# A change to a kernel

A Trainium2 kernel in raw Bass. Each change is traced through the code before it is run; then its result is given, and at the end why.

## The inputs

From the reference program:

~~~python
D_MODEL = 1024
BATCH = 1
SEQ = 256
DEPTH = 2
DEC_BATCH = 1
DEC_SEQ = 64
PAST_LEN = 512
CHUNK = 64
Q_BLOCK = 128
N_MIXERS = 2
N_DIFF_LAYERS = (DEPTH + 1) // 2
N_FOX_LAYERS = DEPTH // 2
DIFF_HEADS = 8
DIFF_HD = D_MODEL // (2 * DIFF_HEADS)
FOX_HEADS = 16
FOX_HD = D_MODEL // FOX_HEADS
N_GROUPS = 4
EXPERTS_PER_GROUP = 4
N_EXPERTS = N_GROUPS * EXPERTS_PER_GROUP
TOP_K_IN_GROUP = 2
D_EXPERT = 512
EPS = 1e-6
NEG_INF = -1e30
kernel_name = 'hybrid_diff_fox_hmoe_stream_step'
~~~

The reference program's inputs, by name, type and shape:

~~~text
x_prompt: float32 [1, 256, 1024]
x_sample: float32 [1, 64, 1024]
cache_diff_k: float32 [1, 1, 512, 8, 128]
cache_diff_v: float32 [1, 1, 512, 8, 128]
cache_fox_k: float32 [1, 1, 512, 16, 64]
cache_fox_v: float32 [1, 1, 512, 16, 64]
cache_fox_logf: float32 [1, 1, 512, 16]
norm_mix: float32 [2, 1024]
norm_ffn: float32 [2, 1024]
diff_w_in: float32 [1, 1024, 3072]
diff_w_out: float32 [1, 1024, 1024]
diff_q_norm: float32 [1, 64]
diff_k_norm: float32 [1, 64]
diff_lambda_q1: float32 [1, 64]
diff_lambda_k1: float32 [1, 64]
diff_lambda_q2: float32 [1, 64]
diff_lambda_k2: float32 [1, 64]
diff_subln: float32 [1, 128]
fox_w_in: float32 [1, 1024, 4112]
fox_b_f: float32 [1, 16]
fox_w_out: float32 [1, 1024, 1024]
fox_q_norm: float32 [1, 64]
fox_k_norm: float32 [1, 64]
moe_w_group: float32 [2, 1024, 4]
moe_b_group: float32 [2, 4]
moe_w_expert: float32 [2, 1024, 16]
moe_b_expert: float32 [2, 16]
moe_w_gate: float32 [2, 16, 1024, 512]
moe_w_up: float32 [2, 16, 1024, 512]
moe_w_down: float32 [2, 16, 512, 1024]
~~~

## The kernel

This version passes the check below. Parts that the changes do not touch are left out, as marked.

~~~python
from contextlib import ExitStack
import math
import numpy as np
import concourse.bass as bass
from concourse import mybir
F32 = mybir.dt.float32
F32R = mybir.dt.float32r
I32 = mybir.dt.int32
ALU = mybir.AluOpType
ACT = mybir.ActivationFunctionType
AX = mybir.AxisListType.X
P = 128
D = 1024
SEQ, DEC, PAST = 256, 64, 512
TILES = 3
TOK = TILES * P
KB = D // P
HD = 64
PAIRS = D // P
FOX_HEADS = 16
GROUPS, PER_GROUP, EXPERTS = 4, 4, 16
F = 512
EPS = 1e-6
SCALE = HD ** -0.5
CHUNK = 64
CAP = 128
LAMBDA_INIT = 0.8 - 0.6 * math.exp(0.0)
ROWS = [128, 128, 64]
PTILES = PAST // P
RAW, HI = 6, 4
UNIT = 2048
PER_LOOP = 2 * 3 * PER_GROUP
IN_BLOCKS = [6, 8]
OUT_BLOCKS = D // F
BASE_IN, BASE_OUT, BASE_MOE = [0, 0], [0, 0], [0, 0]
# ... lines 36 to 39 left out
    BASE_MOE[_l] = BASE_OUT[_l] + 2 * OUT_BLOCKS
    _n = BASE_MOE[_l] + GROUPS * PER_LOOP
UNITS = _n
ORDER = [("g", 0), ("u", 0), ("g", 1), ("u", 1), ("d", 0), ("g", 2), ("u", 2), ("d", 1),
         ("g", 3), ("u", 3), ("d", 2), ("d", 3)]
C_ID, C_IOTA, C_TRI, C_BEFORE, C_AFTER, C_ONE = (i * P for i in range(6))
C_VALID = 6 * P
C_PRIO = C_VALID + TILES
C_WIDTH = C_PRIO + 4 + 1
KEYS = [128, 256, 576]
BCOL = [0, 128, 384]
BIAS = 960
# ... lines 52 to 72 left out
    def __init__(self, base, i, g=0):
        n = base + i
        self.slot, self.hslot, self.static = n % RAW, n % HI, n
        self.n = g * PER_LOOP + n
        self.arrivals = g * (16 * PER_LOOP // RAW) + 16 * (n // RAW + 1)
def build(nc, A):
    with ExitStack() as ctx:
        S = lambda name: ctx.enter_context(nc.semaphore(name))
        start = (nc.sbuf_base + 63) // 32 * 32
        at = [start]
        def sb(name, shape, dt=F32, offset=None):
            size = (int(np.prod(shape[1:])) * 4 + 31) // 32 * 32
            if offset is None:
                offset = at[0]
                at[0] += size
            return nc.alloc_sbuf_tensor_at(name, shape, dt, offset=offset)
# ... lines 89 to 94 left out
        ident = cst[:, C_ID:C_ID + P]
        iota = cst[:, C_IOTA:C_IOTA + P]
        tri = cst[:, C_TRI:C_TRI + P]
        before = cst[:, C_BEFORE:C_BEFORE + P]
        after = cst[:, C_AFTER:C_AFTER + P]
# ... lines 100 to 121 left out
        hT_hi = sb("hT_hi", [P, KB, TOK], F32R, offset=region)
        hT_lo = sb("hT_lo", [P, KB, TOK], F32R, offset=region + 12288)
# ... lines 124 to 162 left out
        xT_hi = sb("xT_hi", [P, KB, P], F32R)
        xT_lo = sb("xT_lo", [P, KB, P], F32R)
        pick = sb("pick", [P, TILES, P], F32R)
        pickT = sb("pickT", [P, TILES, P], F32R)
        act_g = sb("act_g", [P, F])
        hid = sb("hid", [P, F])
        hidT_hi = sb("hidT_hi", [P, 4, P], F32R)
        hidT_lo = sb("hidT_lo", [P, 4, P], F32R)
        y_hi = sb("y_hi", [P, D], F32R)
        y_lo = sb("y_lo", [P, D], F32R)
# ... lines 173 to 178 left out
        slot_gate = sb("slot_gate", [P, 4])
# ... lines 180 to 183 left out
        def rt(*shape):
            n = int(np.prod(shape))
            ap = r_[:, rcol[0]:rcol[0] + n]
            rcol[0] += n
            if len(shape) == 2:
                ap = ap.rearrange("p (a b) -> p a b", a=shape[0])
            return ap
# ... lines 191 to 196 left out
        ps = ctx.enter_context(nc.psum_tensor("ps", [P, 8, 512], F32))
        raw_ready = [S(f"raw_ready{i}") for i in range(RAW)]
        hi_ready, lo_ready, units_used = S("hi_ready"), S("lo_ready"), S("units_used")
# ... lines 200 to 204 left out
        chain = {"dve": 0, "pool": 0}
        def link(eng, which, ins):
            chain[which] += 1
            s = dve_chain if which == "dve" else pool_chain
            ins.then_inc(s, 1)
            eng.wait_ge(s, chain[which])
        per_layer = dict(
            sq0=3, rstd0=1, h_ready0=3, tr0=6, hi0=6, lo0=6, proj_done=12, qk_sq=12, qk_ms=12, qk_r=4, qk_n1=12,
# ... lines 213 to 218 left out
            routed=1, pos_copied=4, pick_ready=4, gathered=8, slot_done=4, x_hi=8, x_lo=8, silu_done=16, hid_done=16,
            hT_done=16, hT_hi=16, hT_lo=16, y_hi=8, y_lo=8, back_done=24, x_added=24)
        L = {name: S(name) for name in per_layer}
        BEFORE = [{name: l * n for name, n in per_layer.items()} for l in range(2)]
        OV = [{name: S(f"{name}{l}") for name in ("flag_ready", "over_load", "over_used", "over_act", "over_hid", "over_tr",
# ... lines 224 to 227 left out
        W_IN = [A["diff_w_in"][0], A["fox_w_in"][0]]
        W_OUT = [A["diff_w_out"][0], A["fox_w_out"][0]]
        K_CACHE = [A["cache_diff_k"].rearrange("a b s h d -> (a b s) (h d)"), A["cache_fox_k"].rearrange("a b s h d -> (a b s) (h d)")]
        V_CACHE = [A["cache_diff_v"].rearrange("a b s h d -> (a b s) (h d)"), A["cache_fox_v"].rearrange("a b s h d -> (a b s) (h d)")]
        K_OUT = [[A[n].rearrange("a b s h d -> (a b s) (h d)") for n in ("new_diff_k_prompt", "new_diff_k_sample")],
                 [A[n].rearrange("a b s h d -> (a b s) (h d)") for n in ("new_fox_k_prompt", "new_fox_k_sample")]]
        V_OUT = [[A[n].rearrange("a b s h d -> (a b s) (h d)") for n in ("new_diff_v_prompt", "new_diff_v_sample")],
# ... lines 235 to 237 left out
        def token_rows(prompt, sample, t):
            return prompt[t * P:(t + 1) * P, :] if t < 2 else sample[0:DEC, :]
        def items():
            for j in range(3 * PAIRS):
                yield j, j // 3, j % 3
        def in_kind(b):
            return "qqkkvvgg"[b]
        def acc(b, t):
            return ps[:, 3 * (b % 2) + t, :]
        def src_proj(w, b, half):
            return w[half * 512:(half + 1) * 512, b * F:(b + 1) * F].rearrange("(k p) n -> p k n", p=P)
        def src_moe(l, e, kind, half):
            name = {"g": "moe_w_gate", "u": "moe_w_up", "d": "moe_w_down"}[kind]
            w = A[name][l]
            w = w[bass.ds(e, 1), :, :]
            n = 512 if kind != "d" else 256
            return w[:, half * n:(half + 1) * n, :].rearrange("e (k p) n -> p (e k) n", p=P)
        def wait_sum(eng, B, name, base, b, t):
            if t < TILES - 1:
                eng.wait_ge(L[name], B[name] + 2 * b + t + 1)
            else:
                eng.wait_ge(units_used, Unit(base, 2 * b + 1).n + 1)
        def raw_view(slot, kind):
            return w_raw[:, slot, :].rearrange("p (k n) -> p k n", n=F if kind != "d" else D)
        block = ctx.enter_context(nc.Block())
        @block.sync
        def _(sp):
# ... lines 265 to 267 left out
            sp.dma_start(gain[:, 0, :], A["norm_mix"][0, :].partition_broadcast(P)).then_inc(gain_loaded[0][0], 16)
            def load_unit(U, kind, src):
                if U.static >= RAW:
                    sp.wait_ge(units_used, U.n - RAW + 1)
                sp.dma_start(raw_view(U.slot, kind), src).then_inc(raw_ready[U.slot], 16)
            def moe_group(l, g):
                for m, (kind, e) in enumerate(ORDER):
                    for half in range(2):
                        load_unit(Unit(BASE_MOE[l], 2 * m + half, g), kind, src_moe(l, g * PER_GROUP + e, kind, half))
            for l in range(2):
# ... lines 278 to 283 left out
                with sp.Fori(0, GROUPS - 1) as g:
                    moe_group(l, g)
                moe_group(l, GROUPS - 1)
# ... lines 287 to 292 left out
                with sp.If(flag_v > 0):
                    with sp.Fori(0, EXPERTS) as e:
                        for t in range(TILES):
                            for j, (kind, half) in enumerate([("g", 0), ("g", 1), ("u", 0), ("u", 1), ("d", 0), ("d", 1)]):
                                sp.wait_ge(OV[l]["over_used"], e * 18 + 6 * t + j + 1)
                                sp.dma_start(over_w[:, :].rearrange("p (k n) -> p k n", n=F if kind != "d" else D),
                                             src_moe(l, e, kind, half)).then_inc(OV[l]["over_load"], 16)
                    sp.wait_ge(OV[l]["over_x"], EXPERTS * TILES)
            sp.wait_ge(L["x_added"], 2 * 6 * GROUPS)
            for t in range(TILES):
                sp.dma_start(token_rows(A["y_prompt"][0], A["y_sample"][0], t), x[0:ROWS[t], t, :]).then_inc(stores_done, 16)
            sp.wait_ge(stores_done, 16 * TILES)
        @block.gpsimd
        def _(pool):
# ... lines 307 to 329 left out
            def rms(B, squares, done):
                pool.wait_ge(L[squares], B[squares] + TILES)
                link(pool, "pool", pool.tensor_scalar(mean, ss, 1.0 / D, EPS, ALU.mult, ALU.add))
                pool.tensor_tensor(rstd, mean, neghalf[:, 0:TILES], ALU.pow).then_inc(L[done], 1)
            for l in range(2):
                B = BEFORE[l]
# ... lines 336 to 345 left out
                def load_pair(p):
                    cols = slice(p * P, (p + 1) * P)
                    if p >= 2:
                        pool.wait_ge(L["past_tr"], B["past_tr"] + p - 1)
                    pool.dma_start(k_past[:, p % 2, :, :], K_CACHE[l][:, cols].rearrange("(i p) n -> p i n", p=P)).then_inc(L[f"k_loaded{p % 2}"], 16)
                    if p >= 2:
                        pool.wait_ge(L["pv_done"], B["pv_done"] + 3 * (p - 2) + 3)
                    pool.dma_start(v_past[:, p % 2, :, :], V_CACHE[l][:, cols].rearrange("(i p) n -> p i n", p=P)).then_inc(L[f"v_loaded{p % 2}"], 16)
# ... lines 354 to 408 left out
        def _(act):
            A_ = nc.scalar.activation
            def split_hi(U):
                act.wait_ge(raw_ready[U.slot], U.arrivals)
                if U.static >= HI:
                    act.wait_ge(units_used, U.n - HI + 1)
                A_(w_hi[:, U.hslot, :], w_raw[:, U.slot, :], ACT.Copy).then_inc(hi_ready, 1)
            def split_slab(base, k, g=0):
                for half in range(2):
                    split_hi(Unit(base, 2 * k + half, g))
            split_slab(0, 0)
            split_slab(0, 1)
            for l in range(2):
                B = BEFORE[l]
# ... lines 423 to 477 left out
                def past_keys(p):
                    act.wait_ge(L["past_tr"], B["past_tr"] + p + 1)
                    A_(kT_past[:, p % 2, :], ps[:, 5, :], ACT.Copy).then_inc(L["past_ev"], 1)
                def exps(j, t):
                    act.wait_ge(L["neg_done"], B["neg_done"] + j + 1)
                    n = KEYS[t]
                    for c in range(2 if t < 2 else 1):
                        s = probs[:, j % 3, c * n:(c + 1) * n]
                        ins = A_(s, s, ACT.Exp, bias=nmx[:, j % 3, c:c + 1], scale=SCALE, accum_out=sm[:, j % 3, c:c + 1])
                    ins.then_inc(L["exp_done"], 1)
                def copy_dT(j, t):
                    act.wait_ge(L["dT_done"], B["dT_done"] + j + 1)
                    if t < 2:
                        n = KEYS[t] * (1 if l == 0 else 2)
                        A_(dT[:, j % 2, 0:n], ps[:, 4, 0:n], ACT.Copy).then_inc(L["dT_copied"], 1)
                    else:
                        q = DEC if l == 0 else P
                        A_(dT[:, j % 2, 0:4 * q], ps[:, 4, 0:4 * q], ACT.Copy)
                        last = ps[0:DEC, 7, 0:q]
                        A_(dT[0:DEC, j % 2, 4 * q:5 * q], last, ACT.Copy).then_inc(L["dT_copied"], 1)
# ... lines 498 to 526 left out
                for i in range(2 * TILES):
                    t, half = divmod(i, 2)
                    act.wait_ge(L["tr1"], B["tr1"] + i + 1)
                    A_(h2T[:, 4 * half:4 * half + 4, t * P:(t + 1) * P], ps[:, i, :].rearrange("p (k n) -> p k n", k=4), ACT.Copy).then_inc(L["ev1"], 1)
                for t in range(TILES):
                    A_(h2_hi[:, t, :], h2[:, t, :], ACT.Copy).then_inc(L["h2hi"], 1)
                act.wait_ge(L["logit_sb"], B["logit_sb"] + 1)
                A_(ge, gd, ACT.Exp).then_inc(L["gexp"], 1)
                act.wait_ge(L["logit_sb"], B["logit_sb"] + 2)
                A_(e2, dv, ACT.Exp).then_inc(L["gexp"], 1)
                def moe_group(g, last):
                    def silu(e):
                        act.wait_ge(units_used, Unit(BASE_MOE[l], 2 * ORDER.index(("g", e)) + 1, g).n + 1)
                        if e >= 1:
                            act.wait_ge(L["hid_done"], B["hid_done"] + g * 4 + e)
                        A_(act_g[:, :], ps[:, 0, :], ACT.Silu).then_inc(L["silu_done"], 1)
                    def hidden_hi(e):
                        act.wait_ge(L["hT_done"], B["hT_done"] + g * 4 + e + 1)
                        A_(hidT_hi[:, :, :].rearrange("p k n -> p (k n)"), ps[:, 2, :], ACT.Copy).then_inc(L["hT_hi"], 1)
                    for i in range(2):
                        act.wait_ge(L["gathered"], B["gathered"] + g * 2 + i + 1)
                        A_(xT_hi[:, 4 * i:4 * i + 4, :].rearrange("p k n -> p (k n)"), ps[:, 5 + i, :], ACT.Copy).then_inc(L["x_hi"], 1)
                    after_m = {0: [(silu, 0)], 2: [(silu, 1), (hidden_hi, 0)], 5: [(silu, 2), (hidden_hi, 1)],
                               8: [(silu, 3), (hidden_hi, 2)], 10: [(hidden_hi, 3)]}
                    for m in range(12):
                        for f, e in after_m.get(m, []):
                            f(e)
                        if not (last and m >= 10 and l == 1):
                            split_slab(BASE_MOE[l], m + 2, g)
                    act.wait_ge(units_used, Unit(BASE_MOE[l], PER_LOOP - 1, g).n + 1)
                    for i in range(2):
                        A_(y_hi[:, i * F:(i + 1) * F], ps[:, 3 + i, :], ACT.Copy).then_inc(L["y_hi"], 1)
                with act.Fori(0, GROUPS - 1) as g:
                    moe_group(g, False)
                moe_group(GROUPS - 1, True)
                act.wait_ge(OV[l]["flag_ready"], 1)
                flag_v = act.value_load(flag[0:1, 0:1])
                with act.If(flag_v > 0):
                    with act.Fori(0, EXPERTS) as e:
                        for t in range(TILES):
                            act.wait_ge(OV[l]["over_used"], e * 18 + 6 * t + 3)
                            A_(act_g[:, :], ps[:, 0, :], ACT.Silu).then_inc(OV[l]["over_act"], 1)
                            act.wait_ge(OV[l]["over_tr"], e * TILES + t + 1)
                            A_(over_hT[:, :], ps[:, 2, :], ACT.Copy).then_inc(OV[l]["over_ht"], 1)
                            act.wait_ge(OV[l]["over_x"], e * TILES + t + 1)
        @block.tensor
        def _(pe):
            mm, tr = nc.tensor.matmul, nc.tensor.transpose
            def split_mm(out, a_hi, a_lo, b_hi, b_lo, start, stop):
                mm(out, a_hi, b_hi, start=start, stop=False)
                mm(out, a_hi, b_lo, start=False, stop=False)
                return mm(out, a_lo, b_hi, start=False, stop=stop)
            def unit_parts(U, n):
                hi = w_hi[:, U.hslot, :].rearrange("p (k n) -> p k n", n=n)
                lo = w_lo[:, U.slot, :].rearrange("p (k n) -> p k n", n=n)
                return hi, lo
            def transposes(B, src, ready, done, counts=(1, 2, 3)):
                for i in range(2 * TILES):
                    t, half = divmod(i, 2)
                    pe.wait_ge(L[ready], B[ready] + counts[t])
                    for k in range(4):
                        c = (4 * half + k) * P
                        ins = tr(ps[:, i, k * P:(k + 1) * P], src[:, t, c:c + P], ident)
                    ins.then_inc(L[done], 1)
            def project(B, base, b, a_hi, a_lo, low, done, free):
                for half in range(2):
                    U = Unit(base, 2 * b + half)
# ... lines 594 to 609 left out
            for l in range(2):
                B = BEFORE[l]
# ... lines 612 to 634 left out
                def free_in(b, t):
                    if b >= 2:
                        if in_kind(b - 2) in "qk":
                            pe.wait_ge(L["qk_n1"], B["qk_n1"] + 3 * (b - 2) + t + 1)
                        else:
                            pe.wait_ge(L["v_copied"], B["v_copied"] + 3 * (b - 6) + t + 1)
                def transpose_qk(b):
                    for t in range(TILES):
                        i = 3 * b + t
                        pe.wait_ge(L["qk_normed"], B["qk_normed"] + i + 1)
                        if i >= 2:
                            pe.wait_ge(L["qk_evac"], B["qk_evac"] + i - 1)
                        elif l == 1:
                            pe.wait_ge(fox["off_lo"], 2)
                        for k in range(4):
                            ins = tr(ps[:, 6 + i % 2, k * P:(k + 1) * P], qk[:, b % 2, t, k * P:(k + 1) * P], ident)
                        ins.then_inc(L["qk_tr"], 1)
# ... lines 652 to 656 left out
                def past_keys(p):
                    pe.wait_ge(L[f"k_loaded{p % 2}"], B["k_loaded0"] + 16 * (p // 2 + 1))
                    if p == 0:
                        (pe.wait_ge(L["v_copied"], B["v_copied"] + 6) if l == 0 else pe.wait_ge(L["g_exp"], B["g_exp"] + 6))
                    else:
                        pe.wait_ge(L["past_ev"], B["past_ev"] + p)
                    for i in range(PTILES):
                        ins = tr(ps[:, 5, i * P:(i + 1) * P], k_past[:, p % 2, i, :], ident)
                    ins.then_inc(L["past_tr"], 1)
                def offsets(out, head, n, width, a, stop=True):
                    if width == P:
                        sel = ident_r[0:FOX_HEADS, head:head + 1].to_broadcast([FOX_HEADS, P])
                    else:
                        sel = pick_heads[:, head // 2, :]
                    mm(out, sel, off_hi[:, a:a + n], start=False, stop=False)
                    return mm(out, sel, off_lo[:, a:a + n], start=False, stop=True)
# ... lines 673 to 763 left out
                def free_out(b, t):
                    pass
# ... lines 766 to 783 left out
                pe.wait_ge(L["h2lo"], B["h2lo"] + TILES)
                pe.wait_ge(L["routed"], B["routed"] + 1)
                def moe_group(g):
                    pe.wait_ge(L["pick_ready"], B["pick_ready"] + g + 1)
                    for i in range(2):
                        for k in range(4):
                            kb = 4 * i + k
                            for t in range(TILES):
                                for part, src in enumerate((h2_hi, h2_lo)):
                                    ins = mm(ps[:, 5 + i, k * P:(k + 1) * P], src[:, t, kb * P:(kb + 1) * P], pick[:, t, :],
                                             start=(t == 0 and part == 0), stop=(t == TILES - 1 and part == 1))
                        ins.then_inc(L["gathered"], 1)
                    for t in range(TILES):
                        mm(ps[:, 7, 384:392], pick[:, t, :], gates_hl[:, t, :], start=(t == 0), stop=(t == TILES - 1))
                    for t in range(TILES):
                        ins = tr(ps[:, 7, t * P:(t + 1) * P], pick[:, t, :].bitcast(F32), ident)
                    ins.then_inc(L["slot_done"], 1)
                    def into(m, bank, done):
                        for half in range(2):
                            U = Unit(BASE_MOE[l], 2 * m + half, g)
                            pe.wait_ge(lo_ready, U.n + 1)
                            hi, lo = unit_parts(U, F)
                            for k in range(4):
                                kb = 4 * half + k
                                ins = split_mm(ps[:, bank, :], xT_hi[:, kb, :], xT_lo[:, kb, :], hi[:, k, :], lo[:, k, :],
                                               start=(kb == 0), stop=(kb == KB - 1))
                            ins.then_inc(units_used, 1)
                    def down(m, e):
                        pe.wait_ge(L["hT_lo"], B["hT_lo"] + g * 4 + e + 1)
                        for half in range(2):
                            U = Unit(BASE_MOE[l], 2 * m + half, g)
                            pe.wait_ge(lo_ready, U.n + 1)
                            hi, lo = unit_parts(U, D)
                            for k in range(2):
                                fb = 2 * half + k
                                for c in range(2):
                                    cs = slice(c * F, (c + 1) * F)
                                    ins = split_mm(ps[:, 3 + c, :], hidT_hi[:, fb, :], hidT_lo[:, fb, :], hi[:, k, cs], lo[:, k, cs],
                                                   start=(e == 0 and fb == 0), stop=(e == 3 and fb == 3))
                            ins.then_inc(units_used, 1)
                    def hidden_T(e):
                        pe.wait_ge(L["hid_done"], B["hid_done"] + g * 4 + e + 1)
                        for k in range(4):
                            ins = tr(ps[:, 2, k * P:(k + 1) * P], hid[:, k * P:(k + 1) * P], ident)
                        ins.then_inc(L["hT_done"], 1)
                    pe.wait_ge(L["x_lo"], B["x_lo"] + g * 2 + 2)
                    for m, (kind, e) in enumerate(ORDER):
                        if kind == "g":
                            if e >= 1:
                                pe.wait_ge(L["silu_done"], B["silu_done"] + g * 4 + e)
                            into(m, 0, None)
                        elif kind == "u":
                            into(m, 1, None)
                        else:
                            down(m, e)
                        if m in (2, 5, 8, 10):
                            hidden_T({2: 0, 5: 1, 8: 2, 10: 3}[m])
                    pe.wait_ge(L["y_lo"], B["y_lo"] + g * 2 + 2)
                    for i in range(2 * TILES):
                        t, c = divmod(i, 2)
                        if i >= 2:
                            pe.wait_ge(L["x_added"], B["x_added"] + g * 6 + i - 1)
                        cs = slice(c * F, (c + 1) * F)
                        mm(ps[:, 5 + c, :], pickT[:, t, :], y_hi[:, cs], start=True, stop=False)
                        mm(ps[:, 5 + c, :], pickT[:, t, :], y_lo[:, cs], start=False, stop=True).then_inc(L["back_done"], 1)
                    pe.wait_ge(L["x_added"], B["x_added"] + g * 6 + 6)
                with pe.Fori(0, GROUPS - 1) as g:
                    moe_group(g)
                moe_group(GROUPS - 1)
# ... lines 853 to 883 left out
        def _(dve):
            v = nc.vector
            def split_lo(U):
                dve.wait_ge(hi_ready, U.n + 1)
                v.tensor_tensor(w_lo[:, U.slot, :], w_raw[:, U.slot, :], w_hi[:, U.hslot, :].bitcast(F32), ALU.subtract).then_inc(lo_ready, 1)
            def split_slab(base, k, g=0):
                for half in range(2):
                    split_lo(Unit(base, 2 * k + half, g))
            def norm(B, rstd_name, which, l, dst, done):
                dve.wait_ge(L[rstd_name], B[rstd_name] + 1)
                for t in range(TILES):
                    v.scalar_tensor_tensor(dst[:, t, :], x[:, t, :], rstd[:, t:t + 1], gain[:, which, :], ALU.mult, ALU.mult).then_inc(L[done], 1)
# ... lines 896 to 898 left out
            for l in range(2):
                B = BEFORE[l]
# ... lines 901 to 1015 left out
                def take_o(j, p, t):
                    dve.wait_ge(L["pv_done"], B["pv_done"] + j + 1)
                    n = ROWS[t]
                    cs = slice(p * P, (p + 1) * P)
                    if l == 0:
                        v.tensor_copy(o[0:n, t, cs], ps[0:n, 6, 0:P]).then_inc(L["o_done"], 1)
                    else:
                        v.tensor_tensor(o[0:n, t, cs], ps[0:n, 6, 0:P], gate[0:n, t, cs], ALU.mult).then_inc(L["o_done"], 1)
# ... lines 1024 to 1065 left out
                K = lambda ins: link(dve, "dve", ins)
                b4 = lambda ap: ap.unsqueeze(2).to_broadcast([P, 3, 4])
                prio3 = prio.unsqueeze(1).to_broadcast([P, 3, 4])
                def first_of(dst, vals, top_):
                    K(v.tensor_tensor(t4, vals, b4(top_), ALU.is_equal))
                    K(v.tensor_tensor(t4, t4, prio3, ALU.mult))
                    K(v.tensor_reduce(dv, t4, AX, ALU.max))
                    K(v.tensor_tensor(dst, t4, b4(dv), ALU.is_equal))
# ... lines 1074 to 1110 left out
                K(v.tensor_reduce(total, ps[:, 7, 12:16], AX, ALU.max))
                v.tensor_scalar(flag[0:1, 0:1], total[0:1, :], float(CAP), None, ALU.is_gt).then_inc(OV[l]["flag_ready"], 1)
                v.tensor_scalar(over, rank, float(CAP), None, ALU.is_ge).then_inc(L["routed"], 1)
                def build_pick(g):
                    K_ = v.tensor_copy(pos_g[:, :], pos[:, :, bass.ds(g, 1)].rearrange("p t g -> p (t g)"))
                    K_.then_inc(L["pos_copied"], 1)
                    dve.wait_ge(L["pos_copied"], B["pos_copied"] + g + 1)
                    for t in range(TILES):
                        ins = v.tensor_scalar(pick[:, t, :], iota, pos_g[:, t:t + 1], None, ALU.is_equal)
                    ins.then_inc(L["pick_ready"], 1)
                def moe_group(g, last):
                    build_pick(g)
                    dve.wait_ge(L["slot_done"], B["slot_done"] + g + 1)
                    v.tensor_copy(pickT[:, :, :].rearrange("p t n -> p (t n)"), ps[:, 7, 0:384])
                    v.tensor_reduce(slot_gate[:, :], ps[:, 7, 384:392].rearrange("p (a e) -> p e a", a=2), AX, ALU.add)
                    for i in range(2):
                        dve.wait_ge(L["x_hi"], B["x_hi"] + g * 2 + i + 1)
                        xs = slice(4 * i, 4 * i + 4)
                        v.tensor_tensor(xT_lo[:, xs, :].rearrange("p k n -> p (k n)"), ps[:, 5 + i, :],
                                        xT_hi[:, xs, :].rearrange("p k n -> p (k n)").bitcast(F32), ALU.subtract).then_inc(L["x_lo"], 1)
                    def hidden(e):
                        U = Unit(BASE_MOE[l], 2 * ORDER.index(("u", e)) + 1, g)
                        dve.wait_ge(units_used, U.n + 1)
                        dve.wait_ge(L["silu_done"], B["silu_done"] + g * 4 + e + 1)
                        v.scalar_tensor_tensor(hid[:, :], act_g[:, :], slot_gate[:, e:e + 1], ps[:, 1, :], ALU.mult, ALU.mult).then_inc(L["hid_done"], 1)
                    def hidden_lo(e):
                        dve.wait_ge(L["hT_hi"], B["hT_hi"] + g * 4 + e + 1)
                        v.tensor_tensor(hidT_lo[:, :, :].rearrange("p k n -> p (k n)"), ps[:, 2, :],
                                        hidT_hi[:, :, :].rearrange("p k n -> p (k n)").bitcast(F32), ALU.subtract).then_inc(L["hT_lo"], 1)
                    after_m = {1: [(hidden, 0)], 2: [(hidden_lo, 0)], 3: [(hidden, 1)], 5: [(hidden_lo, 1)], 6: [(hidden, 2)],
                               8: [(hidden_lo, 2)], 9: [(hidden, 3)], 10: [(hidden_lo, 3)]}
                    for m in range(12):
                        for f, e in after_m.get(m, []):
                            f(e)
                        if not (last and m >= 10 and l == 1):
                            split_slab(BASE_MOE[l], m + 2, g)
                    for i in range(2):
                        dve.wait_ge(L["y_hi"], B["y_hi"] + g * 2 + i + 1)
                        cs = slice(i * F, (i + 1) * F)
                        v.tensor_tensor(y_lo[:, cs], ps[:, 3 + i, :], y_hi[:, cs].bitcast(F32), ALU.subtract).then_inc(L["y_lo"], 1)
                    for i in range(2 * TILES):
                        t, c = divmod(i, 2)
                        dve.wait_ge(L["back_done"], B["back_done"] + g * 6 + i + 1)
                        xs = x[:, t, c * F:(c + 1) * F]
                        v.tensor_tensor(xs, xs, ps[:, 5 + c, :], ALU.add).then_inc(L["x_added"], 1)
                with dve.Fori(0, GROUPS - 1) as g:
                    moe_group(g, False)
                moe_group(GROUPS - 1, True)
# ... lines 1159 to 1161 left out
                with dve.If(flag_v > 0):
# ... lines 1163 to 1167 left out
                    with dve.Fori(0, EXPERTS) as e:
# ... lines 1169 to 1171 left out
                        for t in range(TILES):
                            dve.wait_ge(OV[l]["over_used"], e * 18 + 6 * t + 5)
                            dve.wait_ge(OV[l]["over_act"], e * TILES + t + 1)
                            v.scalar_tensor_tensor(hid[:, :], act_g[:, :], over_col[:, t:t + 1], ps[:, 1, :], ALU.mult, ALU.mult).then_inc(OV[l]["over_hid"], 1)
                            dve.wait_ge(OV[l]["over_used"], e * 18 + 6 * t + 7)
                            for c in range(2):
# ... lines 1178 to 1181 left out
_OUT_SHAPES = [
# ... lines 1183 to 1190 left out
def kernel(**inputs):
# ... lines 1192 to 1197 left out
    for name, a in host.items():
        arrays[f"in_{name}"] = a
        aps[name] = nc.dram_tensor(f"in_{name}", a.shape, mybir.dt.from_np(a.dtype), kind="ExternalInput").ap()
    for name, shape in _OUT_SHAPES:
        aps[name] = nc.dram_tensor(f"out_{name}", shape, F32, kind="ExternalOutput").ap()
# ... lines 1203 to 1206 left out
~~~

## The check

Each version is built for the chip and then run in the instruction-level simulator with its race detector on. The run must end, and the outputs must be finite and agree with the reference within bounds. A version can fail by a data race, a semaphore race, a deadlock, NaN or inf, wrong values, a read of memory that it has not written, or a refusal by the build. The simulator fills memory that was never written with NaN and refuses most reads of bytes that still belong to an earlier tile.

## Change 1, to the kernel above

~~~diff
--- before.py
+++ after.py
@@ -40,8 +40,10 @@
     BASE_MOE[_l] = BASE_OUT[_l] + 2 * OUT_BLOCKS
     _n = BASE_MOE[_l] + GROUPS * PER_LOOP
 UNITS = _n
-ORDER = [("g", 0), ("u", 0), ("g", 1), ("u", 1), ("d", 0), ("g", 2), ("u", 2), ("d", 1),
-         ("g", 3), ("u", 3), ("d", 2), ("d", 3)]
+FIRST = [("g", 0), ("u", 0)]
+ORDER = [("g", 1), ("u", 1), ("d", 0), ("g", 2), ("u", 2), ("d", 1), ("g", 3), ("u", 3), ("d", 2),
+         ("g", 4), ("d", 3), ("u", 4)]
+LAST = [m for m in ORDER if m[1] < PER_GROUP]
 C_ID, C_IOTA, C_TRI, C_BEFORE, C_AFTER, C_ONE = (i * P for i in range(6))
 C_VALID = 6 * P
 C_PRIO = C_VALID + TILES
@@ -257,6 +259,9 @@
                 eng.wait_ge(L[name], B[name] + 2 * b + t + 1)
             else:
                 eng.wait_ge(units_used, Unit(base, 2 * b + 1).n + 1)
+        def wait_matrix(eng, l, order, what, g):
+            m0 = 0 if order is FIRST else 2
+            eng.wait_ge(units_used, Unit(BASE_MOE[l], 2 * (m0 + order.index(what)) + 1, g).n + 1)
         def raw_view(slot, kind):
             return w_raw[:, slot, :].rearrange("p (k n) -> p k n", n=F if kind != "d" else D)
         block = ctx.enter_context(nc.Block())
@@ -270,10 +275,10 @@
                 if U.static >= RAW:
                     sp.wait_ge(units_used, U.n - RAW + 1)
                 sp.dma_start(raw_view(U.slot, kind), src).then_inc(raw_ready[U.slot], 16)
-            def moe_group(l, g):
-                for m, (kind, e) in enumerate(ORDER):
+            def load_matrices(l, order, m0, g):
+                for m, (kind, e) in enumerate(order):
                     for half in range(2):
-                        load_unit(Unit(BASE_MOE[l], 2 * m + half, g), kind, src_moe(l, g * PER_GROUP + e, kind, half))
+                        load_unit(Unit(BASE_MOE[l], 2 * (m0 + m) + half, g), kind, src_moe(l, g * PER_GROUP + e, kind, half))
             for l in range(2):
                 for b in range(2 * l, IN_BLOCKS[l]):
                     for half in range(2):
@@ -281,9 +286,10 @@
                 for b in range(OUT_BLOCKS):
                     for half in range(2):
                         load_unit(Unit(BASE_OUT[l], 2 * b + half), "p", src_proj(W_OUT[l], b, half))
+                load_matrices(l, FIRST, 0, 0)
                 with sp.Fori(0, GROUPS - 1) as g:
-                    moe_group(l, g)
-                moe_group(l, GROUPS - 1)
+                    load_matrices(l, ORDER, 2, g)
+                load_matrices(l, LAST, 2, GROUPS - 1)
                 if l == 0:
                     for b in range(2):
                         for half in range(2):
@@ -534,31 +540,42 @@
                 A_(ge, gd, ACT.Exp).then_inc(L["gexp"], 1)
                 act.wait_ge(L["logit_sb"], B["logit_sb"] + 2)
                 A_(e2, dv, ACT.Exp).then_inc(L["gexp"], 1)
-                def moe_group(g, last):
-                    def silu(e):
-                        act.wait_ge(units_used, Unit(BASE_MOE[l], 2 * ORDER.index(("g", e)) + 1, g).n + 1)
-                        if e >= 1:
-                            act.wait_ge(L["hid_done"], B["hid_done"] + g * 4 + e)
-                        A_(act_g[:, :], ps[:, 0, :], ACT.Silu).then_inc(L["silu_done"], 1)
-                    def hidden_hi(e):
-                        act.wait_ge(L["hT_done"], B["hT_done"] + g * 4 + e + 1)
-                        A_(hidT_hi[:, :, :].rearrange("p k n -> p (k n)"), ps[:, 2, :], ACT.Copy).then_inc(L["hT_hi"], 1)
+                def silu(order, e, g):
+                    wait_matrix(act, l, order, ("g", e), g)
+                    if order is not FIRST:
+                        act.wait_ge(L["hid_done"], B["hid_done"] + g * 4 + e)
+                    A_(act_g[:, :], ps[:, 0, :], ACT.Silu).then_inc(L["silu_done"], 1)
+                def hidden_hi(e, g):
+                    act.wait_ge(L["hT_done"], B["hT_done"] + g * 4 + e + 1)
+                    A_(hidT_hi[:, :, :].rearrange("p k n -> p (k n)"), ps[:, 2, :], ACT.Copy).then_inc(L["hT_hi"], 1)
+                def gathered_hi(g):
                     for i in range(2):
                         act.wait_ge(L["gathered"], B["gathered"] + g * 2 + i + 1)
                         A_(xT_hi[:, 4 * i:4 * i + 4, :].rearrange("p k n -> p (k n)"), ps[:, 5 + i, :], ACT.Copy).then_inc(L["x_hi"], 1)
-                    after_m = {0: [(silu, 0)], 2: [(silu, 1), (hidden_hi, 0)], 5: [(silu, 2), (hidden_hi, 1)],
-                               8: [(silu, 3), (hidden_hi, 2)], 10: [(hidden_hi, 3)]}
-                    for m in range(12):
-                        for f, e in after_m.get(m, []):
-                            f(e)
-                        if not (last and m >= 10 and l == 1):
-                            split_slab(BASE_MOE[l], m + 2, g)
-                    act.wait_ge(units_used, Unit(BASE_MOE[l], PER_LOOP - 1, g).n + 1)
-                    for i in range(2):
-                        A_(y_hi[:, i * F:(i + 1) * F], ps[:, 3 + i, :], ACT.Copy).then_inc(L["y_hi"], 1)
+                def moe_round(order, g):
+                    last = order is LAST
+                    for m, (kind, e) in enumerate(order):
+                        if kind == "g":
+                            silu(order, e, g)
+                        if (kind, e) in (("g", 1), ("g", 2), ("g", 3)):
+                            hidden_hi(e - 1, g)
+                        if (kind, e) == ("u", 3) and not last:
+                            gathered_hi(g + 1)
+                        if (kind, e) == ("d", 2):
+                            hidden_hi(3, g)
+                        if (kind, e) == ("d", 3):
+                            wait_matrix(act, l, order, ("d", 3), g)
+                            for i in range(2):
+                                A_(y_hi[:, i * F:(i + 1) * F], ps[:, 3 + i, :], ACT.Copy).then_inc(L["y_hi"], 1)
+                        if not (last and m >= len(order) - 2 and l == 1):
+                            split_slab(BASE_MOE[l], m + 4, g)
+                gathered_hi(0)
+                silu(FIRST, 0, 0)
+                split_slab(BASE_MOE[l], 2)
+                split_slab(BASE_MOE[l], 3)
                 with act.Fori(0, GROUPS - 1) as g:
-                    moe_group(g, False)
-                moe_group(GROUPS - 1, True)
+                    moe_round(ORDER, g)
+                moe_round(LAST, GROUPS - 1)
                 act.wait_ge(OV[l]["flag_ready"], 1)
                 flag_v = act.value_load(flag[0:1, 0:1])
                 with act.If(flag_v > 0):
@@ -783,7 +800,7 @@
                 ins.then_inc(L["ranks"], 1)
                 pe.wait_ge(L["h2lo"], B["h2lo"] + TILES)
                 pe.wait_ge(L["routed"], B["routed"] + 1)
-                def moe_group(g):
+                def gather(g):
                     pe.wait_ge(L["pick_ready"], B["pick_ready"] + g + 1)
                     for i in range(2):
                         for k in range(4):
@@ -798,46 +815,35 @@
                     for t in range(TILES):
                         ins = tr(ps[:, 7, t * P:(t + 1) * P], pick[:, t, :].bitcast(F32), ident)
                     ins.then_inc(L["slot_done"], 1)
-                    def into(m, bank, done):
-                        for half in range(2):
-                            U = Unit(BASE_MOE[l], 2 * m + half, g)
-                            pe.wait_ge(lo_ready, U.n + 1)
-                            hi, lo = unit_parts(U, F)
-                            for k in range(4):
-                                kb = 4 * half + k
-                                ins = split_mm(ps[:, bank, :], xT_hi[:, kb, :], xT_lo[:, kb, :], hi[:, k, :], lo[:, k, :],
-                                               start=(kb == 0), stop=(kb == KB - 1))
-                            ins.then_inc(units_used, 1)
-                    def down(m, e):
-                        pe.wait_ge(L["hT_lo"], B["hT_lo"] + g * 4 + e + 1)
-                        for half in range(2):
-                            U = Unit(BASE_MOE[l], 2 * m + half, g)
-                            pe.wait_ge(lo_ready, U.n + 1)
-                            hi, lo = unit_parts(U, D)
-                            for k in range(2):
-                                fb = 2 * half + k
-                                for c in range(2):
-                                    cs = slice(c * F, (c + 1) * F)
-                                    ins = split_mm(ps[:, 3 + c, :], hidT_hi[:, fb, :], hidT_lo[:, fb, :], hi[:, k, cs], lo[:, k, cs],
-                                                   start=(e == 0 and fb == 0), stop=(e == 3 and fb == 3))
-                            ins.then_inc(units_used, 1)
-                    def hidden_T(e):
-                        pe.wait_ge(L["hid_done"], B["hid_done"] + g * 4 + e + 1)
+                def into(m, bank, g):
+                    for half in range(2):
+                        U = Unit(BASE_MOE[l], 2 * m + half, g)
+                        pe.wait_ge(lo_ready, U.n + 1)
+                        hi, lo = unit_parts(U, F)
                         for k in range(4):
-                            ins = tr(ps[:, 2, k * P:(k + 1) * P], hid[:, k * P:(k + 1) * P], ident)
-                        ins.then_inc(L["hT_done"], 1)
-                    pe.wait_ge(L["x_lo"], B["x_lo"] + g * 2 + 2)
-                    for m, (kind, e) in enumerate(ORDER):
-                        if kind == "g":
-                            if e >= 1:
-                                pe.wait_ge(L["silu_done"], B["silu_done"] + g * 4 + e)
-                            into(m, 0, None)
-                        elif kind == "u":
-                            into(m, 1, None)
-                        else:
-                            down(m, e)
-                        if m in (2, 5, 8, 10):
-                            hidden_T({2: 0, 5: 1, 8: 2, 10: 3}[m])
+                            kb = 4 * half + k
+                            ins = split_mm(ps[:, bank, :], xT_hi[:, kb, :], xT_lo[:, kb, :], hi[:, k, :], lo[:, k, :],
+                                           start=(kb == 0), stop=(kb == KB - 1))
+                        ins.then_inc(units_used, 1)
+                def down(m, e, g):
+                    pe.wait_ge(L["hT_lo"], B["hT_lo"] + g * 4 + e + 1)
+                    for half in range(2):
+                        U = Unit(BASE_MOE[l], 2 * m + half, g)
+                        pe.wait_ge(lo_ready, U.n + 1)
+                        hi, lo = unit_parts(U, D)
+                        for k in range(2):
+                            fb = 2 * half + k
+                            for c in range(2):
+                                cs = slice(c * F, (c + 1) * F)
+                                ins = split_mm(ps[:, 3 + c, :], hidT_hi[:, fb, :], hidT_lo[:, fb, :], hi[:, k, cs], lo[:, k, cs],
+                                               start=(e == 0 and fb == 0), stop=(e == 3 and fb == 3))
+                        ins.then_inc(units_used, 1)
+                def hidden_T(e, g):
+                    pe.wait_ge(L["hid_done"], B["hid_done"] + g * 4 + e + 1)
+                    for k in range(4):
+                        ins = tr(ps[:, 2, k * P:(k + 1) * P], hid[:, k * P:(k + 1) * P], ident)
+                    ins.then_inc(L["hT_done"], 1)
+                def back(g):
                     pe.wait_ge(L["y_lo"], B["y_lo"] + g * 2 + 2)
                     for i in range(2 * TILES):
                         t, c = divmod(i, 2)
@@ -846,10 +852,32 @@
                         cs = slice(c * F, (c + 1) * F)
                         mm(ps[:, 5 + c, :], pickT[:, t, :], y_hi[:, cs], start=True, stop=False)
                         mm(ps[:, 5 + c, :], pickT[:, t, :], y_lo[:, cs], start=False, stop=True).then_inc(L["back_done"], 1)
-                    pe.wait_ge(L["x_added"], B["x_added"] + g * 6 + 6)
+                def moe_round(order, g):
+                    last = order is LAST
+                    for m, (kind, e) in enumerate(order):
+                        if kind == "g":
+                            pe.wait_ge(L["silu_done"], B["silu_done"] + g * 4 + e)
+                            if e == PER_GROUP:
+                                pe.wait_ge(L["x_lo"], B["x_lo"] + g * 2 + 4)
+                            into(2 + m, 0, g)
+                        elif kind == "u":
+                            into(2 + m, 1, g)
+                        else:
+                            down(2 + m, e, g)
+                        if (kind, e) in (("g", 1), ("g", 2), ("g", 3)):
+                            hidden_T(e - 1, g)
+                        if (kind, e) == ("u", 3) and not last:
+                            gather(g + 1)
+                        if (kind, e) == ("d", 2):
+                            hidden_T(3, g)
+                    back(g)
+                gather(0)
+                pe.wait_ge(L["x_lo"], B["x_lo"] + 2)
+                into(0, 0, 0)
+                into(1, 1, 0)
                 with pe.Fori(0, GROUPS - 1) as g:
-                    moe_group(g)
-                moe_group(GROUPS - 1)
+                    moe_round(ORDER, g)
+                moe_round(LAST, GROUPS - 1)
                 pe.wait_ge(OV[l]["flag_ready"], 1)
                 flag_v = pe.value_load(flag[0:1, 0:1])
                 with pe.If(flag_v > 0):
@@ -1118,44 +1146,63 @@
                     for t in range(TILES):
                         ins = v.tensor_scalar(pick[:, t, :], iota, pos_g[:, t:t + 1], None, ALU.is_equal)
                     ins.then_inc(L["pick_ready"], 1)
-                def moe_group(g, last):
-                    build_pick(g)
-                    dve.wait_ge(L["slot_done"], B["slot_done"] + g + 1)
-                    v.tensor_copy(pickT[:, :, :].rearrange("p t n -> p (t n)"), ps[:, 7, 0:384])
-                    v.tensor_reduce(slot_gate[:, :], ps[:, 7, 384:392].rearrange("p (a e) -> p e a", a=2), AX, ALU.add)
+                def hidden(order, e, g):
+                    wait_matrix(dve, l, order, ("u", e), g)
+                    dve.wait_ge(L["silu_done"], B["silu_done"] + g * 4 + e + 1)
+                    ge_ = slot_gate[:, e % PER_GROUP:e % PER_GROUP + 1]
+                    v.scalar_tensor_tensor(hid[:, :], act_g[:, :], ge_, ps[:, 1, :], ALU.mult, ALU.mult).then_inc(L["hid_done"], 1)
+                def hidden_lo(e, g):
+                    dve.wait_ge(L["hT_hi"], B["hT_hi"] + g * 4 + e + 1)
+                    v.tensor_tensor(hidT_lo[:, :, :].rearrange("p k n -> p (k n)"), ps[:, 2, :],
+                                    hidT_hi[:, :, :].rearrange("p k n -> p (k n)").bitcast(F32), ALU.subtract).then_inc(L["hT_lo"], 1)
+                def gathered_lo(g):
                     for i in range(2):
                         dve.wait_ge(L["x_hi"], B["x_hi"] + g * 2 + i + 1)
                         xs = slice(4 * i, 4 * i + 4)
                         v.tensor_tensor(xT_lo[:, xs, :].rearrange("p k n -> p (k n)"), ps[:, 5 + i, :],
                                         xT_hi[:, xs, :].rearrange("p k n -> p (k n)").bitcast(F32), ALU.subtract).then_inc(L["x_lo"], 1)
-                    def hidden(e):
-                        U = Unit(BASE_MOE[l], 2 * ORDER.index(("u", e)) + 1, g)
-                        dve.wait_ge(units_used, U.n + 1)
-                        dve.wait_ge(L["silu_done"], B["silu_done"] + g * 4 + e + 1)
-                        v.scalar_tensor_tensor(hid[:, :], act_g[:, :], slot_gate[:, e:e + 1], ps[:, 1, :], ALU.mult, ALU.mult).then_inc(L["hid_done"], 1)
-                    def hidden_lo(e):
-                        dve.wait_ge(L["hT_hi"], B["hT_hi"] + g * 4 + e + 1)
-                        v.tensor_tensor(hidT_lo[:, :, :].rearrange("p k n -> p (k n)"), ps[:, 2, :],
-                                        hidT_hi[:, :, :].rearrange("p k n -> p (k n)").bitcast(F32), ALU.subtract).then_inc(L["hT_lo"], 1)
-                    after_m = {1: [(hidden, 0)], 2: [(hidden_lo, 0)], 3: [(hidden, 1)], 5: [(hidden_lo, 1)], 6: [(hidden, 2)],
-                               8: [(hidden_lo, 2)], 9: [(hidden, 3)], 10: [(hidden_lo, 3)]}
-                    for m in range(12):
-                        for f, e in after_m.get(m, []):
-                            f(e)
-                        if not (last and m >= 10 and l == 1):
-                            split_slab(BASE_MOE[l], m + 2, g)
-                    for i in range(2):
-                        dve.wait_ge(L["y_hi"], B["y_hi"] + g * 2 + i + 1)
-                        cs = slice(i * F, (i + 1) * F)
-                        v.tensor_tensor(y_lo[:, cs], ps[:, 3 + i, :], y_hi[:, cs].bitcast(F32), ALU.subtract).then_inc(L["y_lo"], 1)
+                    dve.wait_ge(L["slot_done"], B["slot_done"] + g + 1)
+                    v.tensor_reduce(slot_gate[:, :], ps[:, 7, 384:392].rearrange("p (a e) -> p e a", a=2), AX, ALU.add)
+                def take_pickT():
+                    v.tensor_copy(pickT[:, :, :].rearrange("p t n -> p (t n)"), ps[:, 7, 0:384])
+                def moe_round(order, g):
+                    last = order is LAST
+                    for m, (kind, e) in enumerate(order):
+                        if kind == "u" and e < PER_GROUP:
+                            hidden(order, e, g)
+                        if (kind, e) in (("g", 1), ("g", 2), ("g", 3)):
+                            hidden_lo(e - 1, g)
+                        if (kind, e) == ("u", 1) and not last:
+                            build_pick(g + 1)
+                        if (kind, e) == ("u", 3) and not last:
+                            gathered_lo(g + 1)
+                        if (kind, e) == ("d", 2):
+                            hidden_lo(3, g)
+                        if (kind, e) == ("d", 3):
+                            for i in range(2):
+                                dve.wait_ge(L["y_hi"], B["y_hi"] + g * 2 + i + 1)
+                                cs = slice(i * F, (i + 1) * F)
+                                v.tensor_tensor(y_lo[:, cs], ps[:, 3 + i, :], y_hi[:, cs].bitcast(F32), ALU.subtract).then_inc(L["y_lo"], 1)
+                        if (kind, e) == ("u", PER_GROUP):
+                            hidden(order, e, g)
+                        if not (last and m >= len(order) - 2 and l == 1):
+                            split_slab(BASE_MOE[l], m + 4, g)
                     for i in range(2 * TILES):
                         t, c = divmod(i, 2)
                         dve.wait_ge(L["back_done"], B["back_done"] + g * 6 + i + 1)
                         xs = x[:, t, c * F:(c + 1) * F]
                         v.tensor_tensor(xs, xs, ps[:, 5 + c, :], ALU.add).then_inc(L["x_added"], 1)
+                    if not last:
+                        take_pickT()
+                build_pick(0)
+                gathered_lo(0)
+                take_pickT()
+                split_slab(BASE_MOE[l], 2)
+                hidden(FIRST, 0, 0)
+                split_slab(BASE_MOE[l], 3)
                 with dve.Fori(0, GROUPS - 1) as g:
-                    moe_group(g, False)
-                moe_group(GROUPS - 1, True)
+                    moe_round(ORDER, g)
+                moe_round(LAST, GROUPS - 1)
                 dve.wait_ge(OV[l]["flag_ready"], 1)
                 flag_v = dve.value_load(flag[0:1, 0:1])
                 kept = chain["dve"]
~~~

### Trace

1. Hunks in order.
- Constants: `ORDER` becomes a rotated 12-matrix round with ("g",4), ("d",3), ("u",4) at the end; new `FIRST` and `LAST`.
- `wait_matrix`: waits on `units_used` through `Unit`.
- sync: `load_matrices` over `w_raw` slots and `raw_ready`.
- scalar: `silu`, `hidden_hi`, `gathered_hi`, `moe_round`; banks 0, 2, 3, 4, 5, 6; `act_g`, `hidT_hi`, `xT_hi`, `y_hi`.
- tensor: `gather`, `into`, `down`, `hidden_T`, `back`, `moe_round`; banks 0 to 7; the closing `x_added` wait goes.
- vector: `hidden`, `hidden_lo`, `gathered_lo`, `take_pickT`, `moe_round`; `slot_gate` is now reduced after the `x_lo` subtractions.

2. Unit counts. FIRST gives 4 units, three ORDER rounds give 72, LAST has 10 matrices, so 20. Sum 96 = `GROUPS * PER_LOOP`. Round index m is matrix m+2: units 4..27, then +24 per trip. 24 is divisible by RAW=6 and HI=4, and `arrivals` adds 64 per trip, so slots and counts hold. In the loop the expert index reaches 2*4+4=12, in range.

3. Split lookahead. Before the rounds slabs 2 and 3 are split; inside, m splits slab m+4: 4..15 in ORDER. The next trip starts at 16 = 12+4. LAST splits 4..13, and for l=1 it stops at 11, its last matrix. For l=0, slabs 12 and 13 at g=3 are units base+96 onward, the next layer's. This closes with `m >= len(order) - 2 and l == 1`.

4. Can a round deadlock? Trip g:
- PE g1 needs `silu_done` 4g+1, present from FIRST or from silu(4). `hidden_T(0)` needs `hid_done` 4g+1, present likewise.
- u1 uses slab 3, d0 slab 4. Slab 4 is split by ACT after hidden_hi(0) and by DVE after hidden_lo(0); both need only g1 and hidden_T(0).
- DVE after u1 does hidden(1), then `build_pick(g + 1)`. After u3 PE gathers on `pick_ready` g+2, already issued. ACT and DVE then take the gathered banks before split 11; PE meanwhile needs slab 10 only, split at m=6.
- g4 (slab 11) waits `x_lo` 2g+4, met by gathered_lo(g+1). d3 uses 12, u4 uses 13, split at m=8 and m=9.
- `back(g)` needs `y_lo` 2g+2 from m=10. No cycle appears. LAST is the same without the gather.

5. Semaphore totals. `hid_done` and `silu_done`: 1+4*3+3=16. `gathered`, `x_hi`, `x_lo`: 8. `slot_done` and `pick_ready`: 4. All equal `per_layer`.

6. Banks 5 and 6 after the removed `x_added` wait. Could gather(g+1) overwrite what DVE is still adding for back(g-1)? PE waits for `pick_ready` g+2; `build_pick(g + 1)` is issued on DVE after all six adds of the earlier round, and the Trainium skill describes that queue as strict FIFO. Back(g) writing bank 5 at i=0 follows `x_lo` 2g+4, so the gathered data has been read. In LAST, `y_lo` comes after the earlier adds on DVE. Closed.

7. Bank 7 and `pickT`. back(g) must use group g's `pickT`. `take_pickT` runs after all six `back_done` waits and its old reader is finished. The next PE write of bank 7 is gather(g+2), behind a `pick_ready` issued after that copy. back(g+1) waits for a later `y_lo`. Closed.

8. `hid`, `act_g`, `hidT`. hidden(4) waits u4, which PE issues after hidden_T(3). silu(4) waits `hid_done` 4g+4. hidden_hi(e) waits hT_done(e), issued after down(e-1). Bank 2 is rewritten by hidden_T(e) only after down(e-1) waited on `hT_lo`. Bank 1 is rewritten by u(e) after hidden_T(e-1) waited for its reader; u4 follows hidden_T(3). All ordered.

9. `slot_gate`, read as a per-partition scalar. Who orders its write before the read? Before the change the `tensor_reduce` came before the two `x_lo` subtractions; PE waited `x_lo` g*2+2 before into(0), and hidden(0) waited `units_used`, so the write was covered by a semaphore path back to DVE. Now `gathered_lo` first increments `x_lo` and only then runs `v.tensor_reduce(slot_gate[:, :], ...)`, with no increment.

10. The loop case: gathered_lo(g+1) at u3, then split 11, 12, 13 on DVE with `lo_ready`. hidden(4) waits for u4, slab 13, whose matmuls waited `lo_ready` issued after the reduce. Covered.

11. The opening case: DVE issues gathered_lo(0) (`x_lo` 1, 2, then the reduce), `take_pickT()`, `split_slab(BASE_MOE[l], 2)`, `hidden(FIRST, 0, 0)`. The waits before hidden are:
- `hi_ready` for slab 2: ACT, needing slab 0 used.
- `units_used` for u0: PE into(0), into(1), needing `x_lo` 2 and `lo_ready` of slabs 0 and 1. Those slabs were split before this point, since the opening starts at slab 2.
- `silu_done` 1: needs g0 used.
None depends on any DVE increment after the reduce. `take_pickT` has no increment; slab 2's `lo_ready` is first needed by g1, which is after u0. So the write of `slot_gate` and its read in `hidden` are joined only by queue position.

12. Is queue position enough? The Trainium skill's VectorE page says the DRAIN does not make a same-engine read-after-write safe; a per-partition scalar was read stale without a semaphore. It also says one intervening DVE op removes the staleness, and here three intervene, so the values would probably be right. The check, however, has a race detector, and the kernel itself puts waits on such pairs: `pos_copied` before reading `pos_g` as a scalar, and `link` after each routing step. This points to an unordered RAW being reported.

13. Also at u3, hidden(3) reads `slot_gate` and the reduce of group g+1 overwrites it without a wait depending on hidden(3). That is a WAR in one FIFO.

14. Tail into the next layer: PE banks 0..5 are written again by `transposes`, which waits on a norm-ready count; the DVE norm follows the adds. The start of the overflow branch on PE is left out.

15. Weighing. Counts, slots, banks and progress hold. The one uncovered pair is certain on every schedule: the `slot_gate` reduce against the first `hidden`, in both layers. The forecast is a data race reported there; the doubt is whether the detector accepts in-order distance on one engine.

Verdict before the run: it fails with a data race (chance of passing: 30 in 100).

### Result

The version failed with a data race.

~~~text
RaceCondition: Single-core race (core 0)
READ(slot_gate_117) without proper synchronization with prior op WRITE(slot_gate_117) which is DVE instruction #355, but this READ is only synchronized with DVE instructions through #354.
Prior Instruction I-7988 : DVE TensorReduce wait:S[slot_done]>=1 out=[dt.float32@slot_gate_117_set:[[4, 128], [1, 4]]] in=[dt.float32@ps_set+3968:[[4096, 128], [1, 4], [4, 2]]] op=AluOpType.add axis=AxisListType.X 
Current Instruction I-7996 : DVE TensorScalarPtr wait:S[silu_done]>=1 out=[dt.float32@hid_106_set:[[512, 128], [1, 512]]] in=[dt.float32@act_g_105_set:[[512, 128], [1, 512]], dt.float32@slot_gate_117_set:[[4, 128], [1, 1]], dt.float32@ps_set+512:[[4096, 128], [1, 512]]] op0=AluOpType.mult reverse0=False op1=AluOpType.mult reverse1=False apply_transpose=False is_tensor_scalar_addr=False is_scalar_tensor_tensor=True is_tensor_tensor_scan=False negate_second_output=False  update:S[hid_done]++1
~~~

## Trying a fix

Steps 9 and 11 found this fault: I-7988, DVE #355, is the `slot_gate` reduce in `gathered_lo(0)`, and I-7996 is `hidden(FIRST, 0, 0)`, covered only through #354, the second `x_lo` subtraction. Step 13's overwrite after `hidden(3)` also lacks a wait and is mended too.

~~~diff
--- before.py
+++ after.py
@@ -1157,4 +1157,7 @@
                                     hidT_hi[:, :, :].rearrange("p k n -> p (k n)").bitcast(F32), ALU.subtract).then_inc(L["hT_lo"], 1)
                 def gathered_lo(g):
+                    dve.wait_ge(L["slot_done"], B["slot_done"] + g + 1)
+                    dve.wait_ge(L["hid_done"], B["hid_done"] + g * 4)
+                    v.tensor_reduce(slot_gate[:, :], ps[:, 7, 384:392].rearrange("p (a e) -> p e a", a=2), AX, ALU.add)
                     for i in range(2):
                         dve.wait_ge(L["x_hi"], B["x_hi"] + g * 2 + i + 1)
@@ -1162,6 +1165,4 @@
                         v.tensor_tensor(xT_lo[:, xs, :].rearrange("p k n -> p (k n)"), ps[:, 5 + i, :],
                                         xT_hi[:, xs, :].rearrange("p k n -> p (k n)").bitcast(F32), ALU.subtract).then_inc(L["x_lo"], 1)
-                    dve.wait_ge(L["slot_done"], B["slot_done"] + g + 1)
-                    v.tensor_reduce(slot_gate[:, :], ps[:, 7, 384:392].rearrange("p (a e) -> p e a", a=2), AX, ALU.add)
                 def take_pickT():
                     v.tensor_copy(pickT[:, :, :].rearrange("p t n -> p (t n)"), ps[:, 7, 0:384])
~~~

The reduce now precedes both `x_lo` increments; PE waits for them before `into`, and `units_used` leads back to `hidden`. PE raises `slot_done` without needing `x_lo`, and the four `hidden` calls per group precede the new `hid_done` wait, so neither wait can deadlock. No count changes. The remaining risk is a second fault hidden behind the first, at the layer boundary or in left-out lines. Chance of passing: 77 in 100.

The patched version passed the check.

The pass confirms that the `slot_gate` reduce ahead of the `x_lo` increments is ordered before `hidden`; the patched version was not run on a chip. The patch cures the fault. It gives up the overlap of the `x_lo` subtractions with the gate matmuls and `pick` transposes of `gather`, since they now come after the `slot_done` wait. The `hid_done` wait was not tested alone, so the run does not show that it is needed.

## Why change 1 failed

Before the change the reduce stood ahead of the `x_lo` increments. PE's wait for `x_lo` before `into(0)`, then `units_used`, led back to DVE, so every reader of `slot_gate` was covered. After the change the reduce follows both increments, and in the opening no DVE increment at or after it leads to a wait ahead of `hidden(FIRST, 0, 0)`. The deciding rule, from the message, is that queue position alone does not order a write before a read on DVE.

On a chip, the VectorE page reports a `[P,1]` scalar read stale from the preceding op, and says one intervening DVE op removes this. Three stand here, so only the checker likely objects; not run.

The trace in hindsight. The forecast of a data race was right. Step 11 decided it, with steps 9 and 12. The recount agrees: 4 + 72 + 20 = 96 units, 1 + 12 + 3 = 16 `hid_done` increments, and three DVE ops between reduce and read. The result settles the doubt in step 15: the detector does not accept distance in the DVE queue. Step 13's overwrite is not named by the message; the patched version guards it with `hid_done` at 4(g+1) for the gather of group g+1, a wait that no run tested alone. Step 15 calls the pair of step 11 the one uncovered pair, which overlooks the overwrite that step 13 had just found without a wait. Step 14 rested partly on left-out lines.

To carry over. When a write is moved behind the increments that used to follow it on the same VectorE queue, trace whether each reader's waits still lead back to an increment at or after that write, and do so separately for the code peeled off before the loop.
